# Re-spacing of the attention units and the per-head-pair RWKV preparation steps over the 120 half-thirds of the input projection

A Trainium2 kernel in raw Bass, reviewed for correctness before it was run.

## The reference

~~~python
import jax, jax.numpy as jnp
from jax import lax
import numpy as np
D_MODEL = 1024
BATCH = 1
SEQ = 1024
DEPTH = 1
DEC_BATCH = 8
DEC_SEQ = 4
PAST_LEN = 2048
PAGE_SIZE = 128
HEAD_DIM = 64
A_HEADS = 8
A_WIDTH = A_HEADS * HEAD_DIM
B_HEADS = 8
B_KV_HEADS = 2
B_GROUP = B_HEADS // B_KV_HEADS
B_WIDTH = B_HEADS * HEAD_DIM
B_KV_WIDTH = B_KV_HEADS * HEAD_DIM
MIX_WIDTH = A_WIDTH + B_WIDTH
DECAY_LORA = 64
ICLR_LORA = 64
GATE_LORA = 128
SHIFT_W = 3 * A_WIDTH + DECAY_LORA + ICLR_LORA + GATE_LORA
IN_W = SHIFT_W + B_WIDTH + 2 * B_KV_WIDTH
WINDOW = 128
ATTN_BLOCK = 128
N_GROUPS = 4
EXPERTS_PER_GROUP = 4
N_EXPERTS = N_GROUPS * EXPERTS_PER_GROUP
TOP_K_INNER = 2
EXPERT_FF = 512
MOE_BLOCK = 128
RMS_EPS = 1e-6
LNX_EPS = 64e-5
DECAY_OFFSET = 0.5
kernel_name = "hymba_rwkv7_swa_sink_hiermoe_step"
def rmsnorm(x, g):
    x32 = x.astype(jnp.float32)
    y = x32 * lax.rsqrt(jnp.mean(x32 * x32, axis=-1, keepdims=True) + RMS_EPS)
    return (y * g.astype(jnp.float32)).astype(x.dtype)
def alibi_slopes():
    h = jnp.arange(1, B_HEADS + 1, dtype=jnp.float32)
    return jnp.exp2(-8.0 * h / B_HEADS).reshape(B_KV_HEADS, B_GROUP)
def sink_probs(scores, mask, sink):
    scores = jnp.where(mask, scores, -jnp.inf)
    sk = sink.astype(jnp.float32).reshape(B_KV_HEADS, B_GROUP, 1, 1)
    m = jnp.maximum(jnp.max(scores, axis=-1, keepdims=True), sk)
    p = jnp.exp(scores - m)
    denom = jnp.sum(p, axis=-1, keepdims=True) + jnp.exp(sk - m)
    return p / denom
def swa_prompt(q, k, v, sink):
    Bn, T = q.shape[0], q.shape[1]
    nb = T // ATTN_BLOCK
    scale = HEAD_DIM ** -0.5
    qb = q.reshape(Bn, nb, ATTN_BLOCK, B_KV_HEADS, B_GROUP, HEAD_DIM)
    pad = jnp.zeros((Bn, ATTN_BLOCK, B_KV_HEADS, HEAD_DIM), k.dtype)
    kb = jnp.concatenate([pad, k], axis=1).reshape(Bn, nb + 1, ATTN_BLOCK, B_KV_HEADS, HEAD_DIM)
    vb = jnp.concatenate([pad.astype(v.dtype), v], axis=1).reshape(Bn, nb + 1, ATTN_BLOCK, B_KV_HEADS, HEAD_DIM)
    keys = jnp.concatenate([kb[:, :-1], kb[:, 1:]], axis=2)
    vals = jnp.concatenate([vb[:, :-1], vb[:, 1:]], axis=2)
    s = jnp.einsum('bnqkgd,bnskd->bnkgqs', qb, keys, preferred_element_type=jnp.float32) * scale
    dist = jnp.arange(ATTN_BLOCK)[:, None] + ATTN_BLOCK - jnp.arange(2 * ATTN_BLOCK)[None, :]
    kpos = jnp.arange(nb)[:, None] * ATTN_BLOCK - ATTN_BLOCK + jnp.arange(2 * ATTN_BLOCK)[None, :]
    mask = ((dist >= 0) & (dist < WINDOW))[None, None, None, None] & (kpos >= 0)[None, :, None, None, None, :]
    s = s - alibi_slopes()[:, :, None, None] * dist.astype(jnp.float32)
    p = sink_probs(s, mask, sink)
    o = jnp.einsum('bnkgqs,bnskd->bnqkgd', p.astype(vals.dtype), vals).reshape(Bn, T, B_WIDTH)
    return o, k[:, -WINDOW:], v[:, -WINDOW:]
def swa_sample(q, k, v, sink, win_k, win_v):
    Bn, T = q.shape[0], q.shape[1]
    Wb = win_k.shape[1]
    scale = HEAD_DIM ** -0.5
    keys = jnp.concatenate([win_k.astype(k.dtype), k], axis=1)
    vals = jnp.concatenate([win_v.astype(v.dtype), v], axis=1)
    qg = q.reshape(Bn, T, B_KV_HEADS, B_GROUP, HEAD_DIM)
    s = jnp.einsum('btkgd,bskd->bkgts', qg, keys, preferred_element_type=jnp.float32) * scale
    dist = jnp.arange(T)[:, None] + Wb - jnp.arange(Wb + T)[None, :]
    mask = (dist >= 0) & (dist < WINDOW)
    s = s - alibi_slopes()[:, :, None, None] * dist.astype(jnp.float32)
    p = sink_probs(s, mask, sink)
    o = jnp.einsum('bkgts,bskd->btkgd', p.astype(vals.dtype), vals).reshape(Bn, T, B_WIDTH)
    return o, keys[:, -Wb:], vals[:, -Wb:]
def rwkv_scan(S0, r, w, k, v, kk, a):
    def step(S, inp):
        r_t, w_t, k_t, v_t, kk_t, a_t = inp
        sa = jnp.einsum('bhvk,bhk->bhv', S, kk_t)
        S = S * w_t[:, :, None, :] - sa[..., None] * (kk_t * a_t)[:, :, None, :] + v_t[..., None] * k_t[:, :, None, :]
        y = jnp.einsum('bhvk,bhk->bhv', S, r_t)
        return S, y
    xs = (jnp.swapaxes(r, 0, 1), jnp.swapaxes(w, 0, 1), jnp.swapaxes(k, 0, 1),
          jnp.swapaxes(v, 0, 1), jnp.swapaxes(kk, 0, 1), jnp.swapaxes(a, 0, 1))
    S, ys = lax.scan(step, S0, xs)
    return S, jnp.swapaxes(ys, 0, 1)
def rwkv_mixer(pa, shift_prev, S0, prm):
    Bn, T = pa.shape[0], pa.shape[1]
    f32 = jnp.float32
    pa_prev = jnp.concatenate([shift_prev[:, None, :].astype(pa.dtype), pa[:, :-1]], axis=1)
    xm = (pa + prm['mu_shift'] * (pa_prev - pa)).astype(f32)
    c = np.cumsum([A_WIDTH, A_WIDTH, A_WIDTH, DECAY_LORA, ICLR_LORA])
    r, k, v, wd, ad, gd = jnp.split(xm, [int(i) for i in c], axis=-1)
    w_log = -jax.nn.softplus(-(prm['w_decay0'] + jnp.tanh(wd) @ prm['w_decay_up'])) - DECAY_OFFSET
    decay = jnp.exp(-jnp.exp(w_log))
    a = jax.nn.sigmoid(prm['w_iclr0'] + ad @ prm['w_iclr_up'])
    g = jax.nn.sigmoid(gd) @ prm['w_gate_up']
    kk = (k * prm['k_k']).reshape(Bn, T, A_HEADS, HEAD_DIM)
    kk = kk * lax.rsqrt(jnp.maximum(jnp.sum(kk * kk, axis=-1, keepdims=True), 1e-24))
    k = k * (1.0 + (a - 1.0) * prm['k_a'])
    hs = (Bn, T, A_HEADS, HEAD_DIM)
    rh, kh, vh = r.reshape(hs), k.reshape(hs), v.reshape(hs)
    S, y = rwkv_scan(S0.astype(f32), rh, decay.reshape(hs), kh, vh, kk, a.reshape(hs))
    mu = jnp.mean(y, axis=-1, keepdims=True)
    var = jnp.mean(jnp.square(y - mu), axis=-1, keepdims=True)
    yn = ((y - mu) * lax.rsqrt(var + LNX_EPS)).reshape(Bn, T, A_WIDTH) * prm['lnx_g'] + prm['lnx_b']
    bonus = (jnp.sum(rh * kh * prm['r_k'], axis=-1, keepdims=True) * vh).reshape(Bn, T, A_WIDTH)
    out = (yn + bonus) * g
    return out, S, pa[:, -1]
def hier_moe(h, prm):
    T = h.shape[0]
    h32 = h.astype(jnp.float32)
    pg = jax.nn.softmax(h32 @ prm['w_route_group'] + prm['b_route_group'], axis=-1)
    g_idx = jnp.argmax(pg, axis=-1)
    g_w = jnp.take_along_axis(pg, g_idx[:, None], axis=-1)
    le = (h32 @ prm['w_route_expert'] + prm['b_route_expert']).reshape(T, N_GROUPS, EXPERTS_PER_GROUP)
    le_g = jnp.take_along_axis(le, g_idx[:, None, None], axis=1)[:, 0]
    top_p, top_i = lax.top_k(jax.nn.softmax(le_g, axis=-1), TOP_K_INNER)
    wts = g_w * top_p / jnp.sum(top_p, axis=-1, keepdims=True)
    e_idx = g_idx[:, None] * EXPERTS_PER_GROUP + top_i
    A = T * TOP_K_INNER
    flat_e = e_idx.reshape(A).astype(jnp.int32)
    flat_w = wts.reshape(A)
    flat_tok = jnp.repeat(jnp.arange(T, dtype=jnp.int32), TOP_K_INNER)
    order = jnp.argsort(flat_e)
    se, stok, sw = flat_e[order], flat_tok[order], flat_w[order]
    counts = jnp.bincount(flat_e, length=N_EXPERTS)
    starts = jnp.cumsum(counts) - counts
    padded = (counts + MOE_BLOCK - 1) // MOE_BLOCK * MOE_BLOCK
    pend = jnp.cumsum(padded)
    pstarts = pend - padded
    dest = pstarts[se] + (jnp.arange(A, dtype=jnp.int32) - starts[se])
    n_blocks = -(-A // MOE_BLOCK) + N_EXPERTS
    P = n_blocks * MOE_BLOCK
    xbuf = jnp.zeros((P, h.shape[1]), h.dtype).at[dest].set(h[stok])
    block_e = jnp.clip(jnp.searchsorted(pend, jnp.arange(n_blocks) * MOE_BLOCK, side='right'), 0, N_EXPERTS - 1)
    w_gate, w_up, w_down = prm['w_exp_gate'], prm['w_exp_up'], prm['w_exp_down']
    def expert_block(args):
        xb, e = args
        return (jax.nn.silu(xb @ w_gate[e]) * (xb @ w_up[e])) @ w_down[e]
    ybuf = lax.map(expert_block, (xbuf.reshape(n_blocks, MOE_BLOCK, h.shape[1]), block_e)).reshape(P, -1)
    y = jnp.zeros((T, ybuf.shape[1]), ybuf.dtype).at[stok].add(ybuf[dest] * sw[:, None].astype(ybuf.dtype))
    return y
def trunk_layer(x, shift_prev, S0, win_k, win_v, prm):
    Bn, T, D = x.shape
    h = rmsnorm(x, prm['norm_mix_g'])
    p = h @ prm['w_in']
    pa = p[..., :SHIFT_W]
    pb = p[..., SHIFT_W:]
    o_a, S_new, shift_new = rwkv_mixer(pa, shift_prev, S0, prm)
    q = pb[..., :B_WIDTH].reshape(Bn, T, B_HEADS, HEAD_DIM)
    k = pb[..., B_WIDTH:B_WIDTH + B_KV_WIDTH].reshape(Bn, T, B_KV_HEADS, HEAD_DIM)
    v = pb[..., B_WIDTH + B_KV_WIDTH:].reshape(Bn, T, B_KV_HEADS, HEAD_DIM)
    if win_k is None:
        o_b, kbuf, vbuf = swa_prompt(q, k, v, prm['attn_sink'])
    else:
        o_b, kbuf, vbuf = swa_sample(q, k, v, prm['attn_sink'], win_k, win_v)
    o_b = rmsnorm(o_b, prm['attn_norm_g'])
    mixed = jnp.concatenate([o_a.astype(x.dtype), o_b.astype(x.dtype)], axis=-1)
    x = x + (mixed @ prm['w_out']).astype(x.dtype)
    h2 = rmsnorm(x, prm['norm_ffn_g'])
    x = x + hier_moe(h2.reshape(Bn * T, D), prm).reshape(Bn, T, D).astype(x.dtype)
    return x, S_new, shift_new, kbuf, vbuf
def setup_inputs(seed: int = 0) -> dict:
    key = jax.random.key(seed)
    ks = jax.random.split(key, 32)
    f32 = jnp.float32
    L = DEPTH
    win_buf = min(WINDOW, PAST_LEN)
    def nrm(k, shape, scale):
        return jax.random.normal(k, shape, f32) * scale
    return {
        "x_prompt": nrm(ks[0], (BATCH, SEQ, D_MODEL), 1.0),
        "x_sample": nrm(ks[1], (DEC_BATCH, DEC_SEQ, D_MODEL), 1.0),
        "state_rwkv": nrm(ks[2], (L, DEC_BATCH, A_HEADS, HEAD_DIM, HEAD_DIM), 0.5),
        "state_shift": nrm(ks[3], (L, DEC_BATCH, SHIFT_W), 1.0),
        "cache_win_k": nrm(ks[4], (L, DEC_BATCH, win_buf, B_KV_HEADS, HEAD_DIM), 1.0),
        "cache_win_v": nrm(ks[5], (L, DEC_BATCH, win_buf, B_KV_HEADS, HEAD_DIM), 1.0),
        "norm_mix_g": 1.0 + nrm(ks[6], (L, D_MODEL), 0.02),
        "w_in": nrm(ks[7], (L, D_MODEL, IN_W), D_MODEL ** -0.5),
        "mu_shift": jax.random.uniform(ks[8], (L, SHIFT_W), f32),
        "w_decay0": jax.random.uniform(ks[9], (L, A_WIDTH), f32, -6.0, -1.0),
        "w_decay_up": nrm(ks[10], (L, DECAY_LORA, A_WIDTH), DECAY_LORA ** -0.5),
        "w_iclr0": nrm(ks[11], (L, A_WIDTH), 0.1),
        "w_iclr_up": nrm(ks[12], (L, ICLR_LORA, A_WIDTH), ICLR_LORA ** -0.5),
        "w_gate_up": nrm(ks[13], (L, GATE_LORA, A_WIDTH), GATE_LORA ** -0.5),
        "k_k": 0.85 + nrm(ks[14], (L, A_WIDTH), 0.02),
        "k_a": 1.0 + nrm(ks[15], (L, A_WIDTH), 0.02),
        "r_k": nrm(ks[16], (L, A_HEADS, HEAD_DIM), 0.1),
        "lnx_g": 1.0 + nrm(ks[17], (L, A_WIDTH), 0.02),
        "lnx_b": nrm(ks[18], (L, A_WIDTH), 0.02),
        "attn_sink": nrm(ks[19], (L, B_HEADS), 0.5),
        "attn_norm_g": 1.0 + nrm(ks[20], (L, B_WIDTH), 0.02),
        "w_out": nrm(ks[21], (L, MIX_WIDTH, D_MODEL), MIX_WIDTH ** -0.5),
        "norm_ffn_g": 1.0 + nrm(ks[22], (L, D_MODEL), 0.02),
        "w_route_group": nrm(ks[23], (L, D_MODEL, N_GROUPS), D_MODEL ** -0.5),
        "b_route_group": nrm(ks[24], (L, N_GROUPS), 0.01),
        "w_route_expert": nrm(ks[25], (L, D_MODEL, N_EXPERTS), D_MODEL ** -0.5),
        "b_route_expert": nrm(ks[26], (L, N_EXPERTS), 0.01),
        "w_exp_gate": nrm(ks[27], (L, N_EXPERTS, D_MODEL, EXPERT_FF), D_MODEL ** -0.5),
        "w_exp_up": nrm(ks[28], (L, N_EXPERTS, D_MODEL, EXPERT_FF), D_MODEL ** -0.5),
        "w_exp_down": nrm(ks[29], (L, N_EXPERTS, EXPERT_FF, D_MODEL), EXPERT_FF ** -0.5),
        "norm_final_g": 1.0 + nrm(ks[30], (D_MODEL,), 0.02),
    }
def reference(x_prompt, x_sample, state_rwkv, state_shift, cache_win_k, cache_win_v,
              norm_mix_g, w_in, mu_shift, w_decay0, w_decay_up, w_iclr0, w_iclr_up, w_gate_up,
              k_k, k_a, r_k, lnx_g, lnx_b, attn_sink, attn_norm_g, w_out, norm_ffn_g,
              w_route_group, b_route_group, w_route_expert, b_route_expert,
              w_exp_gate, w_exp_up, w_exp_down, norm_final_g):
    xp, xs = x_prompt, x_sample
    Bp = xp.shape[0]
    rwkv_p, shift_p, kp_list, vp_list = [], [], [], []
    rwkv_s, shift_s, ks_list, vs_list = [], [], [], []
    for l in range(DEPTH):
        prm = dict(norm_mix_g=norm_mix_g[l], w_in=w_in[l], mu_shift=mu_shift[l], w_decay0=w_decay0[l],
                   w_decay_up=w_decay_up[l], w_iclr0=w_iclr0[l], w_iclr_up=w_iclr_up[l], w_gate_up=w_gate_up[l],
                   k_k=k_k[l], k_a=k_a[l], r_k=r_k[l], lnx_g=lnx_g[l], lnx_b=lnx_b[l], attn_sink=attn_sink[l],
                   attn_norm_g=attn_norm_g[l], w_out=w_out[l], norm_ffn_g=norm_ffn_g[l],
                   w_route_group=w_route_group[l], b_route_group=b_route_group[l],
                   w_route_expert=w_route_expert[l], b_route_expert=b_route_expert[l],
                   w_exp_gate=w_exp_gate[l], w_exp_up=w_exp_up[l], w_exp_down=w_exp_down[l])
        shift0 = jnp.zeros((Bp, SHIFT_W), xp.dtype)
        S0 = jnp.zeros((Bp, A_HEADS, HEAD_DIM, HEAD_DIM), jnp.float32)
        xp, S_p, sh_p, k_p, v_p = trunk_layer(xp, shift0, S0, None, None, prm)
        xs, S_s, sh_s, k_s, v_s = trunk_layer(xs, state_shift[l], state_rwkv[l], cache_win_k[l], cache_win_v[l], prm)
        rwkv_p.append(S_p); shift_p.append(sh_p); kp_list.append(k_p); vp_list.append(v_p)
        rwkv_s.append(S_s); shift_s.append(sh_s); ks_list.append(k_s); vs_list.append(v_s)
    y_prompt = rmsnorm(xp, norm_final_g)
    y_sample = rmsnorm(xs, norm_final_g)
    state_rwkv_prompt = jnp.stack(rwkv_p, axis=0)
    state_shift_prompt = jnp.stack(shift_p, axis=0)
    cache_win_k_prompt = jnp.stack(kp_list, axis=0)
    cache_win_v_prompt = jnp.stack(vp_list, axis=0)
    state_rwkv_sample = jnp.stack(rwkv_s, axis=0)
    state_shift_sample = jnp.stack(shift_s, axis=0)
    cache_win_k_sample = jnp.stack(ks_list, axis=0)
    cache_win_v_sample = jnp.stack(vs_list, axis=0)
    return (y_prompt, y_sample, state_rwkv_prompt, state_shift_prompt, cache_win_k_prompt, cache_win_v_prompt,
            state_rwkv_sample, state_shift_sample, cache_win_k_sample, cache_win_v_sample)
_drawn_inputs = setup_inputs
def setup_inputs(seed=0):
    import zlib
    import numpy as np
    out = dict(_drawn_inputs(seed))
    spreads = {}
    factors = {'k_k': 2.988,
     'k_a': 2.674,
     'lnx_g': 5.388,
     'lnx_b': 6.209,
     'attn_norm_g': 3.136,
     'norm_ffn_g': 2.907,
     'b_route_group': 5.874,
     'b_route_expert': 8.0,
     'norm_final_g': 2.746}
    for name, (base, spread) in spreads.items():
        noise = np.random.default_rng([zlib.crc32(name.encode()), seed]).standard_normal(out[name].shape)
        drawn = base * np.exp(spread * noise) if base else spread * noise
        out[name] = __import__('jax').numpy.asarray(drawn.astype(out[name].dtype))
    for name, factor in factors.items():
        out[name] = (out[name] * factor).astype(out[name].dtype)
    return out
~~~

## The kernel before

This version passed the check below.

Parts that the change does not touch are left out, as marked.

~~~python
import numpy as np
import concourse.bass as bass
from concourse import mybir
from contextlib import ExitStack
F32 = mybir.dt.float32
I32 = mybir.dt.int32
U8 = mybir.dt.uint8
ALU = mybir.AluOpType
ACT = mybir.ActivationFunctionType
AX = mybir.AxisListType
P = 128
D = 1024
KB = D // P
SEQ = 1024
DB, DT = 8, 4
NS = DB * DT
TOK = SEQ + NS
HD = 64
AH = 8
AW = AH * HD
BH, BKV = 8, 2
GRP = BH // BKV
SHIFT_W = 3 * AW + 64 + 64 + 128
IN_W = SHIFT_W + BH * HD + 2 * BKV * HD
WIN = 128
NG, EPG = 4, 4
NE = NG * EPG
FF = 512
HP = AH // 2
NT = SEQ // P
W = 1 + SEQ + DB * (DT + 1)
# ... lines 32 to 34 left out
NTT = NT + 1
CAP = 160
SLOTS = NE * CAP
ROUNDS = -(-TOK // CAP)
LV = 6
CH = 64
NC = SEQ // CH
NB_ = 2
JB = NT // NB_
DECAY = float(np.exp(-0.5))
RMS_EPS, LNX_EPS = 1e-6, 64e-5
SRC_BLOCK = [14, 15, 16, 17, 4, 5, 6, 7, 0, 1, 2, 3, 8, 9, 10, 11, 18, 19, 12, 13]
Q_, KK_, VV_, LORA, GD = 0, 16, 17, 18, 19
K_, R_, V_ = (lambda hp: 4 + hp), (lambda hp: 8 + hp), (lambda hp: 12 + hp)
ORDER = [KK_, VV_, 0, 1, 2, 3, LORA] + [f(hp) for hp in range(HP) for f in (K_, V_, R_)] + [GD]
THIRDS = [(0, 0), (1, 0), (0, 1), (1, 1), (0, 2), (1, 2)] + [(n, g) for n in range(2, 20) for g in range(3)]
ARENA = 20 * W + KB * W + HP * W1 + 15504
SEMS = """consts vecs_in lora_in shift_in pad_zero x0 x1 x2 x3 sumsq ms_ok std_ok h_ok hT_ps hT_ok vec_ps vec_ok w0 w1 w2 p_ps p_ok
# ... lines 53 to 63 left out
def constants():
# ... lines 65 to 70 left out
    eye64 = np.tile(np.eye(HD), (2, 1))
    ones = np.ones((P, P))
    iota = np.tile(np.arange(CAP), (P, 1))
    tile_ = np.arange(NT + 1)
    tokid = i[:, None] + P * tile_[None, :]
    table = np.concatenate([ident, head_ones, head_ones / HD, strict, m64, eye64, ones, iota, tokid, tokid < TOK], axis=1)
    levels = []
    for lv in range(LV):
        m = 1 << lv
        low = (k[:, None] // (2 * m) == k[None, :] // (2 * m)) & (k[:, None] % (2 * m) >= m) & (k[None, :] % (2 * m) < m)
        levels += [np.tile(low, (2, 1)), np.tile(low.T, (2, 1))]
    level = np.concatenate(levels, axis=1).astype(np.float32)
    slopes = 2.0 ** (-8.0 * np.arange(1, BH + 1) / BH)
    j = np.arange(2 * P)
    dist = i[:, None] + P - j[None, :]
    ok = (dist >= 0) & (dist < WIN)
    bias = np.stack([np.where(ok, -s * dist, -1e30) for s in slopes], axis=1)
    g, b, t = i // NS, i % NS // DT, i % DT
    j = np.arange(WIN)
    dist = t[:, None] + WIN - j[None, :]
    old = np.where(dist < WIN, dist, -1)
    jb, jt = np.arange(NS) // DT, np.arange(NS) % DT
    new = np.where((b[:, None] == jb) & (jt[None, :] <= t[:, None]), t[:, None] - jt[None, :], -1)
    dist = np.concatenate([old, new], axis=1)
    sbias = np.stack([np.where(dist >= 0, -slopes[kv * GRP + g][:, None] * dist, -1e30) for kv in range(BKV)], axis=1)
    return {"c_table": table.astype(np.float32), "c_level": level, "c_bias": bias.astype(np.float32),
            "c_sbias": sbias.astype(np.float32)}
TABLE = ["ident", "head_ones", "head_mean", "strict", "m64", "eye64", "ones", "iota", "tokid", "valid"]
TABLE_W = dict(ident=P, head_ones=P, head_mean=P, strict=P, m64=P, eye64=HD, ones=P, iota=CAP, tokid=NT + 1, valid=NT + 1)
VECS = ["norm_mix_g", "mu_shift", "w_decay0", "w_iclr0", "k_k", "k_a", "r_k", "lnx_g", "lnx_b", "attn_norm_g"]
VEC_ROWS = [8, 14, 4, 4, 4, 4, 4, 4, 4, 4]
def program(nc, i, o):
    ctx = ExitStack()
    with ctx:
        def sem(name):
            return ctx.enter_context(nc.semaphore(name))
        def sb(name, shape, dt=F32):
            return ctx.enter_context(nc.sbuf_tensor(name, shape, dt))
        table = sb("table", [P, sum(TABLE_W.values())])
        at, T = 0, {}
        for n in TABLE:
            T[n] = table[:, at:at + TABLE_W[n]]
            at += TABLE_W[n]
        ident = T["ident"]
        level = sb("level", [P, 2 * LV * CH], U8)
        vecs = sb("vecs", [P, sum(VEC_ROWS)])
        at, V = 0, {}
        for n, k in zip(VECS, VEC_ROWS):
            V[n] = vecs[:, at:at + k]
            at += k
        omka = sb("omka", [P, HP])
        stat = sb("stat", [P, 64])
        wlora = sb("wlora", [P, AW])
        wgate = sb("wgate", [P, AW])
        gam = sb("gam", [P, 2, HP, NC])
        gamma = sb("gamma", [P, HP, NC])
        shT = sb("shT", [P, 14 * DB])
        tails = sb("tails", [P, 14, 1 + DB])
        arena = sb("arena", [P, ARENA])
        def part(at, n):
            assert at + n <= ARENA, (at, n)
            return arena[:, at:at + n]
        pT = part(0, 20 * W).rearrange("p (b w) -> p b w", b=20)
        HT0 = 20 * W
        hTf = part(HT0, KB * W)
        hT = hTf.rearrange("p (b w) -> p b w", b=KB)
        F0 = HT0 + KB * W + HP * W1
        WR0 = HT0 + KB * W
        T0 = WR0 + 3 * D
        KN0 = T0 + 5 * W1
        SH0 = KN0 + 9 * W1
        wr = part(WR0, 3 * D).rearrange("p (s b c) -> p s b c", s=3, b=KB)
        xt = part(T0, 4 * D).rearrange("p (s d) -> p s d", s=4)
        sqj = part(T0 + 4 * D, D)
        tA, tB, tC, tD, tE = [part(T0 + n * W1, W1) for n in range(5)]
        vecs_rows = part(KN0, P)[0:sum(VEC_ROWS), :]
        levelf = part(KN0 + P, 2 * LV * CH)
        shin = part(SH0, SHIFT_W)[0:DB, :]
        shout = part(SH0, 3 * AW)[0:1 + DB, :]
        NP5 = DB * (DT + 1)
        smp = part(VV_ * W, 6 * P)[0:NP5, :].rearrange("p (a c) -> p a c", a=6)
        lor = pT[:, LORA, 1:W]
        sgd = pT[:, GD, 1:W]
        kn = [KN0, KN0 + 3 * W1, KN0 + 6 * W1, HT0]
        KBT = [part(a, SEQ) for a in kn]
        NBT = [part(a + W1, SEQ) for a in kn]
        BV = [part(a + 2 * W1, W1) for a in kn]
        PINV = KBT[0:3] + [part(KK_ * W, SEQ)]
        NU = BKV * NT
        abias = part(K_(2) * W, 2048).rearrange("p (h k) -> p h k", h=BH)
        sc = part(R_(2) * W, 2048).rearrange("p (s g k) -> p s g k", s=2, g=GRP)
        pt = part(V_(2) * W, 2048).rearrange("p (s g k q) -> p s g k q", s=2, g=GRP, k=2)
        A0 = KN0 + 3 * W1
        vtok = part(A0, 1024).rearrange("p (c d) -> p c d", c=NT)
        pn = part(A0 + 1024, 1024).rearrange("p (g k) -> p g k", g=GRP)
        kc = part(A0 + 2048, 1024).rearrange("p (b d) -> p b d", b=DB)
        vc = part(A0 + 3072, 1024).rearrange("p (b d) -> p b d", b=DB)
        kcT = part(A0 + 4096, 1024).rearrange("p (b k) -> p b k", b=DB)
        sbias = part(A0 + 5120, 320).rearrange("p (v k) -> p v k", v=2)
        ssc = part(A0 + 5440, 320).rearrange("p (v k) -> p v k", v=2)
        sst0 = part(A0 + 5760, 256)
        sst1 = part(A0 + 6016, 256)[0:NS, :]
        assert A0 + 6272 <= SH0
        A1 = KN0 + 2 * W1
        spk0 = part(A1, 256)
        spk1 = part(A1 + 256, 256)[0:NS, :]
        kvnew = part(A1 + 512, 256)[0:NS, :]
        klast = part(A1 + 768, 128)
        ast = part(A1 + 896, 64)
        sinkb = part(A1 + 960, 8)
        sinks = part(A1 + 968, 2)
        assert 970 <= W1
        C0 = HT0 + 3 * W1
        D_ = {}
        for n, a in (("Vt", C0), ("Bt", C0 + 1024), ("ZG", C0 + 2048), ("TT", C0 + 4096), ("LB", WR0), ("LK", WR0 + 2048), ("M", WR0 + 4096)):
            D_[n] = part(a, 2048 if n in ("ZG", "LB", "LK", "M") else 1024)
        assert C0 + 5120 <= WR0
        Kt = pT[:, LORA, 0:1024].rearrange("p (b j c) -> p b j c", b=NB_, j=JB)
        Vt, Bt = (D_[n].rearrange("p (b j c) -> p b j c", b=NB_, j=JB) for n in ("Vt", "Bt"))
        ZG, M, LB, LK = (D_[n].rearrange("p (b u j c) -> p b u j c", b=NB_, u=2, j=JB) for n in ("ZG", "M", "LB", "LK"))
        TT = D_["TT"].rearrange("p (b h t) -> p b h t", b=NB_, h=2 * JB)
        TLU = D_["M"].rearrange("p (b a h t) -> p b a h t", b=NB_, a=2, h=2 * JB)
        TL, U = TLU[:, :, 0], TLU[:, :, 1]
        Sout = D_["TT"][0:HD, 0:512]
        shout2 = D_["TT"][0:1 + DB, 512:768]
        sst = part(WR0 + 6144, 2048).rearrange("p (v k) -> p v k", v=HD // 2)
        assert WR0 + 8192 <= KN0
        svv = part(SH0, DT * 6 * HD).rearrange("p (t a k) -> p t a k", t=DT, a=6)
        stm = part(KK_ * W, 2048).rearrange("p (v k) -> p v k", k=HD)
        ssa = sb("ssa", [P, HD // 2])
        sy = sb("sy", [P, DT, HD // 2])
        YT = KBT
        kvs = sb("kvs", [P, 2, NS])
        qs = sb("qs", [P, GRP * NS])
        yS = sb("yS", [P, HP, NS])
        sv_dram = nc.dram_tensor("sv_dram", [NP5, 6 * AW], F32).ap()
        sy_dram = nc.dram_tensor("sy_dram", [DB * AH, DT, HD], F32).ap()
        yrow = wlora[0:NS, :]
        NTT = NT + 1
        MX = pT[:, 0:8, 1:1 + TOK]
        X20 = 8 * W
        X2 = part(X20, NTT * D).rearrange("p (t d) -> p t d", t=NTT)
        wo = part(WR0, 8 * D).rearrange("p (b n) -> p b n", b=8)
        g_ = [part(C0 + n * W1, W1) for n in range(3)]
        gsq, grs, gms = g_
        assert C0 + 3 * W1 <= C0 + 4096 and WR0 + 8 * D <= KN0
        VM0 = HT0
        osq = part(V_(0) * W, 4 * TOK).rearrange("p (b c) -> p b c", b=4)
        h2 = part(VM0, 2 * D).rearrange("p (s d) -> p s d", s=2)
        sqj2 = part(F0 + 8192 + D, D)
        h2T = part(VM0 + 2 * D, 2 * D).rearrange("p (s b t) -> p s b t", s=2, b=KB)
        gffn = part(F0 + 8192, D)
        wr20 = part(F0 + 8192 + 2 * D, KB * 20).rearrange("p (b n) -> p b n", b=KB)
        rbias = part(F0 + 8192 + 2 * D + 160, 20)
        R0 = F0 + 8192 + 2 * D + 180
        rt_ = {}
        for n, k in (("lg", 180), ("ga", 36), ("gb", 36), ("ohg", 36), ("prod", 144), ("leg", 36), ("oh1", 36), ("oh2", 36), ("OH1", 144), ("OH2", 144),
                     ("OHs", 144), ("tot", 144), ("rank", 144), ("cnt", 16), ("ei", 18), ("rk", 18), ("ov", 18), ("pos", 18), ("m", 9), ("gw", 9), ("m1", 9), ("m2", 9),
                     ("den", 9), ("mc", 1), ("nr", 1), ("cmp", 1), ("OHT", 288)):
            rt_[n] = part(R0, k)
            R0 += k
        hot = part(R0, 2 * CAP).rearrange("p (s r) -> p s r", s=2)
        R0 += 2 * CAP
        gfin = part(R0, D)
        R0 += D
        assert R0 + 2 * D <= ARENA, R0
        posi = sb("posi", [P, 2, NTT], I32)
        idxA = sb("idxA", [P, NE], I32)
        idxB = sb("idxB", [P, NE], I32)
        nround = sb("nround", [P, 1], I32)
        wts2 = sb("wts2", [P, 2, NTT])
        wtr = sb("wtr", [P, 2, NTT])
        STEPS = 4 + 2 * NTT
        eps = sb("eps", [P, 2])
        h2_dram = nc.dram_tensor("h2_dram", [TOK, D], F32).ap()
        y_dram = nc.dram_tensor("y_dram", [SLOTS, D], F32).ap()
        E0 = X20 + NTT * D
        ew = part(E0, 2 * 3 * 4096)
        egate = [ew[:, n * 12288:n * 12288 + 4096].rearrange("p (b f) -> p b f", b=KB) for n in range(2)]
        eup = [ew[:, n * 12288 + 4096:n * 12288 + 8192].rearrange("p (b f) -> p b f", b=KB) for n in range(2)]
        edown = [ew[:, n * 12288 + 8192:(n + 1) * 12288].rearrange("p (b d) -> p b d", b=FF // P) for n in range(2)]
        XB = CAP - P
        xgA = part(0, 2 * D).rearrange("p (s d) -> p s d", s=2)
        xgB = part(2 * D, 2 * D).rearrange("p (s d) -> p s d", s=2)[0:XB]
        xgT = part(4 * D, 2 * KB * CAP).rearrange("p (s b c) -> p s b c", s=2, b=KB)
        eact = part(4 * D + 2 * KB * CAP, 2 * 4 * CAP).rearrange("p (s f c) -> p s f c", s=2, f=4)
        assert 4 * D + 2 * KB * CAP + 10 * CAP <= X20
        egl = part(4 * D + 2 * KB * CAP + 8 * CAP, 2 * CAP).rearrange("p (s c) -> p s c", s=2)
        Y0 = E0 + 24576
        eyA = part(Y0, 2 * D).rearrange("p (s d) -> p s d", s=2)
        assert Y0 + 2 * D <= F0 + 8192 + 2 * D + 180
        TQ = P // XB
        TD = D // TQ
        eyB = part(R0, 2 * TD).rearrange("p (s d) -> p s d", s=2)
        cy = part(E0, NTT * 2 * D).rearrange("p (t k d) -> p t k d", t=NTT, k=2)
        y_slots = y_dram.rearrange("(e c) d -> e c d", c=CAP)
        ps = ctx.enter_context(nc.psum_tensor("ps", [P, 8, 512], F32))
        def smp_src(hp):
            return [tD, tC, pT[:, K_(hp), 1:W], tA, pT[:, R_(hp), 1:W], v_of(hp)]
        s = {n: sem(n) for n in SEMS.split()}
        block = ctx.enter_context(nc.Block())
        def last_third(n):
            return n + 4 if n < 2 else 3 * n + 2
        def w_total(n):
            return sum(32 if Q_ <= ORDER[v] < Q_ + GRP else 16 for v in range(n % 3, n + 1, 3))
        UNIT_AT = {38 + 4 * k // 3: k for k in range(NU + 4)}
        LORA_AT, KK_AT, BONUS_AT = ([2 * q + 1 for q in at] for at in ((31, 37, 43, 50), (33, 39, 45, 52), (36, 42, 49, 58)))
        def toks(i):
            return P if i < NT else NS
        def cols(ap, i):
            if i < NT:
                return ap[:, :, 1 + i * P:1 + (i + 1) * P]
            return ap[:, :, 1 + SEQ:W].rearrange("p b (q t) -> p b q t", t=DT + 1)[:, :, :, 1:]
        def row(h):
            return slice(h % 2 * HD, (h % 2 + 1) * HD)
        def chunk(c):
            return slice(c * CH, (c + 1) * CH)
        def nth(hp, b, lv, levels):
            return NB_ * levels * hp + NB_ * (lv - 1) + b + 1
        def z_of(hp):
            return pT[:, K_(hp), 1:1 + SEQ]
        def r_of(hp):
            return pT[:, R_(hp), 1:1 + SEQ]
        def zr_of(hp):
            return pT[:, K_(hp):R_(hp) + 1:4, 1:1 + SEQ]
        def v_of(hp):
            return pT[:, V_(hp), 1:W]
        def by_chunk(ap, b):
            return ap[:, b * JB * P:(b + 1) * JB * P].rearrange("p (j e t) -> p e j t", j=JB, e=2)
        def raw_sample(ap):
            return ap[:, SEQ:W1]
        def alone(eng):
            eng.nop().then_inc(s["passed"], 1)
        @block.sync
        def _(sp):
            sp.dma_start(table[:, :], i["c_table"]).then_inc(s["consts"], 16)
            def load_x(t):
                if t >= 4:
                    sp.wait_ge(s["hT_ps"], 2 * (t - 3))
                src = i["x_prompt"][0, t * P:(t + 1) * P, :] if t < NT else i["x_sample"].rearrange("b t d -> (b t) d")
                sp.dma_start(xt[0:toks(t), t % 4, :], src).then_inc(s[f"x{t % 4}"], 16)
            for t in range(2):
                load_x(t)
            at = 0
            for n, k in zip(VECS, VEC_ROWS):
                dst = vecs_rows[at:at + k, :]
                src = i[n]
                if n == "r_k":
                    src = src[0].rearrange("(a b) d -> a (b d)", b=2)
                elif n == "attn_norm_g":
                    src = src[0].rearrange("(kv g d) -> g kv d", kv=2, g=GRP)
                    dst = dst.rearrange("g (kv d) -> g kv d", kv=2)
                else:
                    src = src[0].rearrange("(a b) -> a b", b=P)
                sp.dma_start(dst, src).then_inc(s["vecs_in"], 16)
                at += k
            def load_w(n):
                if n >= 3:
                    sp.wait_ge(s["p_ps"], last_third(n - 3) + 1)
                pos = ORDER[n]
                dst = wr[:, n % 3]
                src = i["w_in"][0].rearrange("(b p) c -> p b c", p=P)
                if Q_ <= pos < Q_ + GRP:
                    for kv in range(BKV):
                        c = SHIFT_W + HD * (kv * GRP + pos - Q_)
                        sp.dma_start(dst[:, :, kv * HD:(kv + 1) * HD], src[:, :, c:c + HD]).then_inc(s[f"w{n % 3}"], 16)
                else:
                    c = SRC_BLOCK[pos] * P
                    sp.dma_start(dst, src[:, :, c:c + P]).then_inc(s[f"w{n % 3}"], 16)
            load_x(2)
            load_w(0)
            load_x(3)
            load_w(1)
            for t in range(4, NTT):
                load_x(t)
            sp.dma_start(shin[:, :], i["state_shift"][0]).then_inc(s["shift_in"], 16)
            sp.dma_start(wlora[0:HD, :], i["w_decay_up"][0]).then_inc(s["lora_in"], 16)
            sp.dma_start(wlora[HD:P, :], i["w_iclr_up"][0]).then_inc(s["lora_in"], 16)
            sp.dma_start(wgate[:, :], i["w_gate_up"][0]).then_inc(s["lora_in"], 16)
            load_w(2)
            sp.dma_start(levelf, i["c_level"]).then_inc(s["level_in"], 16)
            for dst, src in ((kc, "cache_win_k"), (vc, "cache_win_v")):
                sp.dma_start(dst, i[src][0].rearrange("b k v d -> k b (v d)")).then_inc(s["cache_in"], 16)
            sp.dma_start(abias, i["c_bias"]).then_inc(s["bias_in"], 16)
            sp.dma_start(sbias, i["c_sbias"]).then_inc(s["bias_in"], 16)
            sink = i["attn_sink"][0]
            sp.dma_start(sinkb, i["attn_sink"].to_broadcast([P, BH])).then_inc(s["bias_in"], 16)
            for kv in range(BKV):
                sp.dma_start(sinks[:, kv:kv + 1], sink[kv * GRP:(kv + 1) * GRP][:, None, None].to_broadcast([GRP, NS, 1])).then_inc(s["bias_in"], 16)
            for n in range(3, 9):
                load_w(n)
            sp.wait_ge(s["sa_act"], 1)
            sp.dma_start(o["cache_win_k_prompt"][0, 0].rearrange("t v d -> t (v d)"), klast).then_inc(s["win_out"], 16)
            sp.dma_start(o["cache_win_v_prompt"][0, 0].rearrange("t v d -> t (v d)"), vtok[:, NT - 1, :]).then_inc(s["win_out"], 16)
            for n, (dst, src) in enumerate((("cache_win_k_sample", "cache_win_k"), ("cache_win_v_sample", "cache_win_v"))):
                flat = lambda ap: ap[0].rearrange("b t v d -> b t (v d)")
                sp.dma_start(flat(o[dst])[:, 0:WIN - DT, :], flat(i[src])[:, DT:, :]).then_inc(s["win_out"], 16)
                sp.dma_start(flat(o[dst])[:, WIN - DT:, :], kvnew[:, n * P:(n + 1) * P]).then_inc(s["win_out"], 16)
            def store_smp(hp):
                sp.wait_ge(s["smp_ok"], 2 * hp + 2)
                sp.dma_start(sv_dram.rearrange("p (a c) -> p a c", a=6)[:, :, hp * P:(hp + 1) * P], smp).then_inc(s["sv_out"], 16)
            for n in range(9, 20):
                load_w(n)
                if n in (14, 16, 18):
                    store_smp((n - 14) // 2)
            store_smp(HP - 1)
            sp.wait_ge(s["ptail_ok"], HP)
            sp.dma_start(o["state_shift_prompt"][0, :, 0:3 * AW], shout[0:1, :]).then_inc(s["sh_out"], 16)
            sp.dma_start(o["state_shift_sample"][0, :, 0:3 * AW], shout[1:1 + DB, :]).then_inc(s["sh_out"], 16)
            sp.wait_ge(s["sh_out"], 32)
            sp.wait_ge(s["sv_out"], 16 * HP)
            for vh in range(2):
                for b in range(DB):
                    q = vh * DB * AH + b * AH
                    sp.dma_start(svv[q:q + AH].rearrange("p t a k -> p (t a) k"),
                                 sv_dram[b * (DT + 1) + 1:(b + 1) * (DT + 1), :].rearrange("t (a h k) -> h (t a) k", a=6, h=AH)).then_inc(s["sv_in"], 16)
            sp.wait_ge(s["scaled"], 2 * HP)
            sp.wait_ge(s["blk_done"], HP)
            sp.wait_ge(s["smp_ps"], 2 * HP)
            states = lambda ap, vh: ap[0].rearrange("b h v k -> (b h) v k")[:, vh * (HD // 2):(vh + 1) * (HD // 2), :]
            for vh in range(2):
                sp.dma_start(sst[vh * HD:(vh + 1) * HD], states(i["state_rwkv"], vh)).then_inc(s["st_in"], 16)
            sp.wait_ge(s["sr_ok"], 1)
            for vh in range(2):
                sp.dma_start(states(o["state_rwkv_sample"], vh), sst[vh * HD:(vh + 1) * HD]).then_inc(s["st_out"], 16)
                sp.dma_start(sy_dram[:, :, vh * (HD // 2):(vh + 1) * (HD // 2)], sy[vh * HD:(vh + 1) * HD]).then_inc(s["sy_out"], 16)
            sp.wait_ge(s["sy_out"], 32)
            sp.wait_ge(s["pool"], 1)
            for b in range(DB):
                sp.dma_start(yrow[b * DT:(b + 1) * DT, :].rearrange("t (h v) -> t h v", h=AH),
                             sy_dram[b * AH:(b + 1) * AH].rearrange("h t v -> t h v")).then_inc(s["sy_in"], 16)
            sp.wait_ge(s["ry_ok"], HP)
            sp.wait_ge(s["st_out"], 32)
            sp.dma_start(wo[:, 4:8, :], i["w_out"][0, 0:AW].rearrange("(b p) n -> p b n", p=P)).then_inc(s["wo_in"], 16)
            for kv in range(BKV):
                a = AW + kv * GRP * HD
                sp.dma_start(wo[kv * HD:(kv + 1) * HD, 0:4, :], i["w_out"][0, a:a + GRP * HD].rearrange("(g d) n -> d g n", d=HD)).then_inc(s["wo_in"], 16)
            sp.wait_ge(s["sf_ok"], 1)
            sp.dma_start(o["state_rwkv_prompt"][0, 0].rearrange("h v k -> v h k"), Sout.rearrange("v (h k) -> v h k", h=AH)).then_inc(s["ptail_out"], 16)
            sp.wait_ge(s["ptail_ok"], HP + 1)
            sp.dma_start(o["state_shift_prompt"][0, :, 3 * AW:SHIFT_W], shout2[0:1, :]).then_inc(s["ptail_out"], 16)
            sp.dma_start(o["state_shift_sample"][0, :, 3 * AW:SHIFT_W], shout2[1:1 + DB, :]).then_inc(s["ptail_out"], 16)
            sp.wait_ge(s["ptail_out"], 48)
            sp.wait_ge(s["f_mx"], 2 * GRP + 2 * HP)
            sp.dma_start(X2[:, 0:NT, :], i["x_prompt"][0].rearrange("(t p) d -> p t d", p=P)).then_inc(s["x2_in"], 16)
            sp.dma_start(X2[0:NS, NT, :], i["x_sample"].rearrange("b t d -> (b t) d")).then_inc(s["x2_in"], 16)
            sp.dma_start(gffn, i["norm_ffn_g"].to_broadcast([P, D])).then_inc(s["g_in"], 16)
            sp.dma_start(gfin, i["norm_final_g"][None, :].to_broadcast([P, D])).then_inc(s["g_in"], 16)
            sp.dma_start(wr20[:, :, 0:NG], i["w_route_group"][0].rearrange("(b p) n -> p b n", p=P)).then_inc(s["g_in"], 16)
            sp.dma_start(wr20[:, :, NG:NG + NE], i["w_route_expert"][0].rearrange("(b p) n -> p b n", p=P)).then_inc(s["g_in"], 16)
            sp.dma_start(rbias[:, 0:NG], i["b_route_group"].to_broadcast([P, NG])).then_inc(s["g_in"], 16)
            sp.dma_start(rbias[:, NG:NG + NE], i["b_route_expert"].to_broadcast([P, NE])).then_inc(s["g_in"], 16)
            for t in range(NTT):
                sp.wait_ge(s["h_ok"], NTT + t + 1)
                sp.dma_start(h2_dram[t * P:t * P + toks(t), :], h2[0:toks(t), t % 2, :]).then_inc(s[f"h2o{t % 2}"], 16)
            def load_expert(e, a):
                for dst, name in ((egate, "w_exp_gate"), (eup, "w_exp_up"), (edown, "w_exp_down")):
                    sp.dma_start(dst[a], i[name][0, e].rearrange("(b p) f -> p b f", p=P)).then_inc(s[f"w{a}"], 16)
            sp.wait_ge(s["g_lg"], NTT)
            sp.wait_ge(s["hT_ps"], 4 * NTT)
            sp.wait_ge(s["h_ok"], 2 * NTT)
            sp.wait_ge(s["h2o0"], 16 * 5)
            sp.wait_ge(s["h2o1"], 16 * 4)
            for a in range(2):
                load_expert(a, a)
            sp.wait_ge(s["n_rounds"], 1)
            rounds = sp.value_load(nround[0:1, 0:1], min_val=1, max_val=ROUNDS)
            with sp.Fori(0, ROUNDS) as r:
                with sp.If(rounds > r):
                    with sp.If(r > 0):
                        for a in range(2):
                            load_expert(a, a)
                    with sp.Fori(1, NE // 2) as q:
                        for a in range(2):
                            sp.wait_ge(s["ya_ps"], 3 * (NE * r + 2 * q + a) - 3)
                            load_expert(2 * q + a, a)
                    sp.wait_ge(s["round_done"], r + 1)
                    alone(sp)
            for t in range(NTT):
                sp.wait_ge(s["fin"], t + 1)
                dst = o["y_prompt"][0, t * P:(t + 1) * P, :] if t < NT else o["y_sample"].rearrange("b t d -> (b t) d")
                sp.dma_start(dst, cy[0:toks(t), t, 0, :]).then_inc(s[f"h2o{t % 2}"], 16)
            sp.wait_ge(s["h2o0"], 2 * 16 * 5)
            sp.wait_ge(s["h2o1"], 2 * 16 * 4)
            sp.wait_ge(s["win_out"], 16 * 6)
            sp.wait_ge(s["sh_out"], 32)
            sp.wait_ge(s["st_out"], 32)
        G512 = [(0, 512), (512, 512), (1024, NS)]
        def y_of(hp, n):
            return YT[hp][:, n * 512:(n + 1) * 512] if n < 2 else yS[:, hp, :]
        def sample4(ap):
            return ap.rearrange("p (b t) -> p b t", t=DT + 1)[:, :, 1:]
        def by4(ap):
            return ap.rearrange("p (b t) -> p b t", t=DT)
        WBASE = [w_total(18), w_total(19)]
        @block.tensor
        def _(pe):
            pe.wait_ge(s["consts"], 16)
            pe.wait_ge(s["vecs_in"], 16 * len(VECS))
            nv = sum(VEC_ROWS)
            pe.transpose(ps[:, 7, 0:nv], vecs_rows[:, :], ident[0:nv, 0:nv]).then_inc(s["vec_ps"], 1)
            def x_turn(t):
                pe.wait_ge(s["h_ok"], t + 1)
                n = toks(t)
                for j in range(2):
                    if t >= 2:
                        pe.wait_ge(s["hT_ok"], 2 * (t - 2) + j + 1)
# ... lines 478 to 503 left out
            def lora(hp):
                c = slice(hp * P, (hp + 1) * P)
                if hp == 0:
                    pe.wait_ge(s["lora_in"], 48)
                    pe.wait_ge(s["lora_act"], 1)
                    pe.wait_ge(s["sc_ok"], NU)
                    pe.wait_ge(s["pt_ok"], NU)
                    pe.wait_ge(s["ob_ok"], NT)
                    pe.wait_ge(s["sa_act"], 8)
# ... lines 513 to 625 left out
            def a_step(k):
                if k < NU:
                    a_scores(k)
                if 2 <= k < NU + 2:
                    a_turn(k - 2)
                if 3 <= k < NU + 3:
                    a_out(k - 3)
                if k in (3, 4):
# ... lines 634 to 642 left out
            TURN_AT = {0: 3, 1: 4, 2: 5, 4: 6, 5: 7, 6: 8}
            for t in range(3):
                x_turn(t)
            for h in range(120):
# ... lines 647 to 651 left out
                elif h == 37:
                    v_turn()
                elif h in UNIT_AT:
                    a_step(UNIT_AT[h])
                if h in LORA_AT:
                    lora(LORA_AT.index(h))
                elif h in KK_AT:
                    kk_norm(KK_AT.index(h))
                elif h in BONUS_AT:
                    bonus(BONUS_AT.index(h))
                    smp_turn(BONUS_AT.index(h))
            QUAD = ((0, 0), (1, 1), (0, 1), (1, 0))
            def r_turn(hp, b):
# ... lines 665 to 969 left out
        def _(act):
# ... lines 971 to 976 left out
            def evict(q):
# ... lines 978 to 981 left out
                if n == 13 and g == 0:
                    act.wait_ge(s["sc_ok"], NU)
                    act.wait_ge(s["p_norm"], NU)
                act.copy(pT[:, pos, a:a + m], ps[:, q % 2, 0:m]).then_inc(s["p_ok"], 1)
                if n >= 6 and g == 2:
# ... lines 987 to 1070 left out
            def a_stepped(k):
                if k >= 5 and k % 2:
                    a_store((k - 5) // 2)
                if 2 <= k < NU + 2:
                    a_turned(k - 2)
                if k < NU:
                    a_exp(k)
                if k in (3, 4):
# ... lines 1079 to 1094 left out
            for h in range(120):
# ... lines 1096 to 1104 left out
                elif h == 37:
                    v_turned()
                elif h in UNIT_AT:
                    a_stepped(UNIT_AT[h])
                if h in LORA_AT:
                    gates(LORA_AT.index(h))
                elif h + 2 in KK_AT:
                    square(KK_AT.index(h + 2))
                elif h in KK_AT:
                    exps(KK_AT.index(h))
                elif h - 2 in KK_AT:
                    root(KK_AT.index(h - 2))
                elif h in BONUS_AT:
                    smp_copy(BONUS_AT.index(h))
            act.wait_ge(s["gam_ok"], 1)
            act.activation(gamma[:, :, :], gam[:, 1, :, :], ACT.Exp, scale=-DECAY).then_inc(s["gamma_ok"], 1)
# ... lines 1121 to 1254 left out
        def _(dve):
# ... lines 1256 to 1383 left out
            dve.wait_ge(s["bias_in"], 16 * 5)
            for k in range(NU + 1):
                if k < NU:
                    a_masked(k)
                if k:
# ... lines 1389 to 1531 left out
            X = rt_
# ... lines 1533 to 1561 left out
            for name, oh in (("OH1", oh1), ("OH2", oh2)):
                O = X[name].rearrange("p (t g j) -> p t g j", t=NTT, g=NG)
# ... lines 1564 to 1731 left out
def kernel(**inputs):
# ... lines 1733 to 1736 left out
    for name, a in {**inputs, **constants()}.items():
        a = np.ascontiguousarray(a)
        arrays[f"in_{name}"] = a
        ins[name] = nc.dram_tensor(f"in_{name}", a.shape, mybir.dt.from_np(a.dtype), kind="ExternalInput").ap()
# ... lines 1741 to 1747 left out
    for name, shape in shapes.items():
        outs[name] = nc.dram_tensor(f"out_{name}", shape, F32, kind="ExternalOutput").ap()
# ... lines 1750 to 1753 left out
~~~

## The change

The input projection is issued as 120 half-steps, and attention units and RWKV preparation are slotted between them so that the tensor engine always has independent work. The change spreads the 20 attention steps evenly, one every second half-step, instead of packing them at three per four half-steps. The lora, kk-norm and bonus steps of the four head pairs then start after the last attention step and follow at a closer, more regular pitch. Only the schedule tables change; the arithmetic is meant to stay the same.

~~~diff
--- before.py
+++ after.py
@@ -272,10 +272,10 @@
         def last_third(n):
             return n + 4 if n < 2 else 3 * n + 2
         def w_total(n):
             return sum(32 if Q_ <= ORDER[v] < Q_ + GRP else 16 for v in range(n % 3, n + 1, 3))
-        UNIT_AT = {38 + 4 * k // 3: k for k in range(NU + 4)}
-        LORA_AT, KK_AT, BONUS_AT = ([2 * q + 1 for q in at] for at in ((31, 37, 43, 50), (33, 39, 45, 52), (36, 42, 49, 58)))
+        UNIT_AT = {38 + 2 * k: k for k in range(NU + 4)}
+        LORA_AT, KK_AT, BONUS_AT = ([2 * q + 1 for q in at] for at in ((38, 43, 48, 53), (40, 45, 50, 54), (42, 47, 52, 58)))
         def toks(i):
             return P if i < NT else NS
         def cols(ap, i):
             if i < NT:
~~~

## The check

The check is the build for the chip, then a run in the instruction-level simulator with its race detector on. The run must end, and the outputs must be finite and agree with the reference within bounds. The ways it can end:

A. it passes
B. a data race: two accesses to the same memory (SBUF, PSUM or DRAM) that nothing orders, a PSUM bank conflict among them
C. a semaphore race: a wait that different increments can meet, or an increment or clear that is not ordered with a wait and can change what the wait sees
D. deadlock or hang: instructions wait on each other for ever, whether the build finds the cycle, the simulator stops, or the run times out
E. NaN or inf turns up in an output or on the way
F. wrong values: finite, but they differ from the reference by more than the check allows
G. a read of memory that was never written or still holds another tile's data, or an access out of bounds
H. the build refuses the kernel: no space, an operand or instruction that the hardware rules do not allow, or a check of the builder such as low-precision accumulation
I. the chip stops the program with an error

## The review, before the run

The tables drive two engine programs, PE and ACT, each with its own dispatch chain. The slots need computing first, then each chain.

**Slots after the change.** `NU` is 16, so `UNIT_AT` holds the even steps 38, 40, ..., 76 for k = 0..19, all distinct. With `2 * q + 1`:
- `LORA_AT` = 77, 87, 97, 107
- `KK_AT` = 81, 91, 101, 109
- `BONUS_AT` = 85, 95, 105, 117

**PE dispatch.** PE tests `h in LORA_AT`, `h in KK_AT` and `h in BONUS_AT` without offsets. The three lists are disjoint, so all four `lora`, `kk_norm` and `bonus`/`smp_turn` calls are issued. The order within each head pair is unchanged.

**ACT dispatch (least trusted).** ACT uses one if/elif chain with offsets. `gates` runs at `LORA_AT`, `square` at `h + 2 in KK_AT`, `exps` at `KK_AT`, `root` at `h - 2 in KK_AT`, and `smp_copy` at `BONUS_AT`. The slots are:
- gates: 77, 87, 97, 107
- square: 79, 89, 99, 107
- exps: 81, 91, 101, 109
- root: 83, 93, 103, 111
- smp_copy: 85, 95, 105, 117

Step 107 appears twice. `LORA_AT[3]` is 2·53+1 and `KK_AT[3] - 2` is 2·54+1−2. At h = 107 the chain takes `if h in LORA_AT: gates(...)`, so `elif h + 2 in KK_AT: square(...)` is not reached. `square(3)` is therefore never emitted.

The old lists put square at 65, 77, 89, 103 and gates at 63, 75, 87, 101. All five sets were disjoint there.

PE still emits `kk_norm(3)` at h = 109, which reduces the squared keys of head pair 3. Its body is not shown, but it must wait for the square that ACT produces. With only three squares emitted, a wait for the fourth is never met.

PE issues in order, so it would stop there with projection halves still to come. ACT then waits for `p_ps`, and DVE and SP wait behind both. The Trainium skill's "Debugging Trainium Hangs" lists unsatisfiable semaphore waits as a main cause of kernel hangs. If square shared a counter with `exps` or `root`, the outcome could instead be a stale read, but a dedicated count is far more likely.

**Attention buffers reused by projection blocks.** `abias`, `sc` and `pt` sit on K_(2), R_(2) and V_(2), the order positions 13, 15 and 14.
- Position 13 starts at half-step 78, after unit step 76. The eviction also keeps `act.wait_ge(s["sc_ok"], NU)` and `act.wait_ge(s["p_norm"], NU)`.
- The last `a_out(15)` runs at k = 18, h = 74. Position 14 starts at h = 84, and its eviction follows a later PE product. Safe.

**lora(0).** It waits for `sc_ok` NU, `pt_ok` NU, `ob_ok` NT and `sa_act` 8. The last unit step is 76, with `a_store(7)` at k = 19, so all of these are issued before 77. Safe.

**Weight loads.** SP waits `sa_act` ≥ 1 before `load_w(9)`, which PE needs at h = 54. Unit steps k = 3 and 4 now fall at 44 and 46, so the sample work hung on them is still early enough. The exact step of the first increment is in left-out code; a later step would also be a hang.

**Sample stores.** `store_smp(0..2)` precede `load_w(15)`, `load_w(17)` and `load_w(19)`, which PE needs at h = 90, 102 and 114. `smp_turn` and `smp_copy` come at 85, 95 and 105, before each. Safe.

**Data readiness.** K_3 is position 16 and ends by h = 101, before square's intended slot 107. R_3 is position 18 and ends by 113, before bonus at 117. R_2 ends by 95, before 105. Safe.

**Shapes and numerics.** No operand, tile, dtype or PSUM address changes, so build refusals, out-of-bounds accesses and precision changes have no new source.

A: 3%, B: 3%, C: 1%, D: 89%, E: 1%, F: 1%, G: 1%, H: 0.5%, I: 0.5%

Forecast: D

## The result

The version deadlocked.

~~~text
DeadlockException: Deadlock detected!
simulate(): machine quiescent with 15 timeline(s) still parked — deadlock:
  core 0 I-1430: parked on SemWait { wait: SyncWait { sync_type: semaphore, id: 130, ant_name: Some("kk_sq"), wait_mode: sem_ge_imm, wait_value: Some(4), wait_reg: None }, receive_overhead_ns: 12 }
  core 0 I-144: parked on SemWait { wait: SyncWait { sync_type: semaphore, id: 148, ant_name: Some("smp_ok"), wait_mode: sem_ge_imm, wait_value: Some(8), wait_reg: None }, receive_overhead_ns: 0 }
  core 0 I-6937: parked on SemWait { wait: SyncWait { sync_type: semaphore, id: 120, ant_name: Some("p_ps"), wait_mode: sem_ge_imm, wait_value: Some(56), wait_reg: None }, receive_overhead_ns: 8 }
  core 0 I-6939: parked on DeviceAcquire { device: Engine { engine: Activation, component: WAIT_STAGE }, role: OTHER, parts: DeviceParts { mask: 65535, mode: 0 } }
  core 0 I-6941: parked on DeviceAcquire { device: Engine { engine: Activation, component: WAIT_STAGE }, role: OTHER, parts: DeviceParts { mask: 65535, mode: 0 } }
  core 0 I-6943: parked on DeviceAcquire { device: Engine { engine: Activation, component: WAIT_STAGE }, role: OTHER, parts: DeviceParts { mask: 65535, mode: 0 } }
  core 0 I-6945: parked on DeviceAcquire { device: Engine { engine: Activation, component: WAIT_STAGE }, role: OTHER, parts: DeviceParts { mask: 65535, mode: 0 } }
  core 0 I-6947: parked on DeviceAcquire { device: Engine { engine: Activation, component: WAIT_STAGE }, role: OTHER, parts: DeviceParts { mask: 65535, mode: 0 } }
  core 0 I-6949: parked on DeviceAcquire { device: Engine { engine: Activation, component: WAIT_STAGE }, role: OTHER, parts: DeviceParts { mask: 65535, mode: 0 } }
  core 0 I-8150: parked on SemWait { wait: SyncWait { sync_type: semaphore, id: 131, ant_name: Some("kk_ps"), wait_mode: sem_ge_imm, wait_value: Some(4), wait_reg: None }, receive_overhead_ns: 7 }
  core 0 I-8151: parked on DeviceAcquire { device: Engine { engine: DVE, component: WAIT_STAGE }, role: OTHER, parts: DeviceParts { mask: 65535, mode: 0 } }
  core 0 I-8152: parked on DeviceAcquire { device: Engine { engine: DVE, component: WAIT_STAGE }, role: OTHER, parts: DeviceParts { mask: 65535, mode: 0 } }
  core 0 I-8154: parked on DeviceAcquire { device: Engine { engine: DVE, component: WAIT_STAGE }, role: OTHER, parts: DeviceParts { mask: 65535, mode: 0 } }
  core 0 I-9399: parked on SemWait { wait: SyncWait { sync_type: semaphore, id: 134, ant_name: Some("bonus_in"), wait_mode: sem_ge_imm, wait_value: Some(4), wait_reg: None }, receive_overhead_ns: 8 }
[cut]
~~~

## The repair

A later version passed the same check. Against the failing version:

~~~diff
--- before.py
+++ after.py
@@ -268,19 +268,19 @@
         def smp_src(hp):
             return [tD, tC, pT[:, K_(hp), 1:W], tA, pT[:, R_(hp), 1:W], v_of(hp)]
         s = {n: sem(n) for n in SEMS.split()}
         block = ctx.enter_context(nc.Block())
         def last_third(n):
             return n + 4 if n < 2 else 3 * n + 2
         def w_total(n):
             return sum(32 if Q_ <= ORDER[v] < Q_ + GRP else 16 for v in range(n % 3, n + 1, 3))
         UNIT_AT = {38 + 2 * k: k for k in range(NU + 4)}
-        LORA_AT, KK_AT, BONUS_AT = ([2 * q + 1 for q in at] for at in ((38, 43, 48, 53), (40, 45, 50, 54), (42, 47, 52, 58)))
+        LORA_AT, KK_AT, BONUS_AT = ([2 * q + 1 for q in at] for at in ((38, 43, 48, 53), (40, 45, 50, 55), (42, 47, 52, 58)))
         def toks(i):
             return P if i < NT else NS
         def cols(ap, i):
             if i < NT:
                 return ap[:, :, 1 + i * P:1 + (i + 1) * P]
             return ap[:, :, 1 + SEQ:W].rearrange("p b (q t) -> p b q t", t=DT + 1)[:, :, :, 1:]
         def row(h):
             return slice(h % 2 * HD, (h % 2 + 1) * HD)
         def chunk(c):
~~~

## Why

**The fault.** The new tables put two ScalarE steps on the same half-step, and the dispatch chain can run only one of them.

With `2 * q + 1`, `LORA_AT` is 77, 87, 97, 107 and `KK_AT` is 81, 91, 101, 109. The ScalarE loop tests these lists in one chain:

- `if h in LORA_AT:` runs `gates` at 77, 87, 97, 107.
- `elif h + 2 in KK_AT:` is meant to run `square` at 79, 89, 99, 107.

At h = 107 the first test is true, because 53 gives 107. The second would also be true, because 54 gives 109 and 109 − 2 = 107. The `elif` is never reached, so `square(3)` is not emitted. The program holds three squares for four head pairs.

TensorE tests `KK_AT` without an offset. Its lists are disjoint, so `kk_norm(3)` is emitted at h = 109.

In the old tables `gates` ran at 63, 75, 87, 101 and `square` at 65, 77, 89, 103, so no step was lost.

**How the message comes about.** On TensorE, `kk_norm(3)` at step 109 comes before the product of steps 110 and 111. On ScalarE, `square(3)` should have come at step 107 and is absent. TensorE therefore waits for an instruction that does not exist, and the other engines wait behind TensorE:

1. `kk_sq` ≥ 4 is the root wait. Three squares cannot take it to 4 if each gives one increment. The bodies of `square` and `kk_norm` are left out, and the message names no engine for this wait, so that count and the waiting engine are inferred from the name, the value and the printed dispatch.
2. `p_ps` ≥ 56 is ScalarE's wait; the instructions queued after it are listed as waiting for the Activation engine. `THIRDS` has 60 entries over 120 half-steps, so steps 108 and 109 are the 55th entry and steps 110 and 111 the 56th. A TensorE stopped in step 109 never issues the 56th, which matches the value.
3. `kk_ps` ≥ 4 is VectorE's wait. It fits the result of `kk_norm(3)`, which TensorE has not produced.
4. `smp_ok` ≥ 8 is the sync engine in the last `store_smp`: `sp.wait_ge(s["smp_ok"], 2 * hp + 2)` with hp = 3. The fourth `smp_turn` and `smp_copy` are at step 117, behind the stopped streams.
5. `bonus_in` ≥ 4 also fits the fourth head pair. The printed text does not name its engine.

**The repair.** One number changes, the fourth entry of `KK_AT`, from 54 to 55. `KK_AT[3]` becomes 111. The ScalarE slots are then:

- gates 77, 87, 97, 107
- square 79, 89, 99, 109
- exps 81, 91, 101, 111
- root 83, 93, 103, 113
- smp_copy 85, 95, 105, 117

All are distinct, so every branch fires four times and `square(3)` enters the program. On TensorE `kk_norm(3)` moves to 111, still between `lora(3)` at 107 and `bonus(3)` at 117. This cures the fault, because the missing producer is emitted and no wait is loosened.

`UNIT_AT` and the other eleven table entries are the same in the failing and passing versions. The even spacing of the attention units is therefore not at fault.

**What is not settled.** The increment inside `square` and the exact waits in `kk_norm` and `exps` are not printed. The chain still silently drops a step when two lists meet; making its branches independent tests is another possible cure, not run.

## On a chip

On a chip TensorE would wait for a `kk_sq` increment that no instruction gives, and the run would end in a timeout; no chip run is shown. This rests on the code, which lacks the fourth `square`, and on the Trainium skill's "Debugging Trainium Hangs", which lists unsatisfiable semaphore waits among the causes of a hang.

## The review in hindsight

The review was right, in letter and in cause. The deciding step was to expand the tables through the offsets of the ScalarE chain instead of comparing the three lists as written. They are disjoint, so TensorE looks safe; only `h + 2 in KK_AT` brings 107 up twice. It then read the order of the `if` and `elif` to see which branch is lost: "`square(3)` is therefore never emitted."

Its predicted chain also held. It said TensorE would stop "with projection halves still to come" and "ACT then waits for `p_ps`"; the tool shows `p_ps` ≥ 56. Its assumption of a separate counter for the square was borne out by `kk_sq`.

It left the timing of `sa_act` open because the code is left out. The run went far past that point, so that suspicion is closed.

## What to carry to other kernels

When a schedule table is retuned, expand it for every engine that reads it, with each reader's offsets such as `h + 2` and `h - 2`, and check that the resulting slots tested in one `if`/`elif` chain are distinct. In an `if`/`elif` chain a collision does not delay a step but removes it. Then count how often each step is emitted on each engine: a consumer emitted four times, each time waiting for one more increment, against a producer emitted three times is a deadlock that can be found by reading.
